# A change to a kernel

A Trainium2 kernel in raw Bass. Each change is traced through the code before it is run; then its result is given, and at the end why.

## The inputs

From the reference program:

~~~python
D_MODEL = 1024
BATCH = 1
SEQ = 512
DEPTH = 1
GRID_W = 64
CTX_LEN = 256
N_HEADS = 8
N_KV_HEADS = 2
HEAD_DIM = 64
WINDOW = 128
BLOCK = 128
ROPE_BASE = 10000.0
M_HEADS = 4
M_DIM = 128
CHUNK = 128
CONV_W = 3
ATT_WIDTH = N_HEADS * HEAD_DIM
KV_WIDTH = N_KV_HEADS * HEAD_DIM
M_WIDTH = M_HEADS * M_DIM
MIX_WIDTH = ATT_WIDTH + M_WIDTH
IN_SPLITS = (ATT_WIDTH, KV_WIDTH, KV_WIDTH, M_WIDTH, M_WIDTH, M_WIDTH, M_WIDTH, 4 * M_HEADS)
IN_COLS = sum(IN_SPLITS)
N_EXPERTS = 16
EXPERT_FF = 512
CAPACITY = 2
EPS = 1e-6
NEG = -1e30
f32 = jnp.float32
DEPTH_2 = 2
A_HEADS = 8
IDX_HEADS = 4
IDX_DIM = 64
TOPK_MAX = 256
B_HEADS = 4
B_VDIM = 2 * HEAD_DIM
D_A = A_HEADS * HEAD_DIM
D_B = B_HEADS * B_VDIM
FFN_HIDDEN = -(-8 * D_MODEL // (3 * 256)) * 256
ROPE_THETA = 10000.0
DENSE_Q_BLOCK = 128
SPARSE_Q_BLOCK = 32
POS_OFFSET_MAX = 4096
D_IN = sum(IN_WIDTHS)
_drawn_inputs = setup_inputs
def setup_inputs(seed=0):
    out = dict(first_inputs(seed))
    for name, value in second_inputs(seed + 1).items():
        if name != "x":
            out[name + "_2"] = value
    return out
def setup_inputs(seed=0):
    import zlib
    import numpy as np
    out = dict(_drawn_inputs(seed))
    spreads = {}
    factors = {'norm1_w': 6.505,
     'norm2_w': 5.445,
     'q_norm_w': 8.0,
     'k_norm_w': 8.0,
     'sink': 8.0,
     'mlstm_norm_w': 5.97,
     'a_q_norm_2': 8.0,
     'a_k_norm_2': 8.0,
     'idx_k_norm_2': 5.566,
     'b_q_norm_2': 5.604,
     'b_k_norm_2': 6.222,
     'b_subln_2': 12.657,
     'ffn_norm_2': 2.829}
    for name, (base, spread) in spreads.items():
        noise = np.random.default_rng([zlib.crc32(name.encode()), seed]).standard_normal(out[name].shape)
        drawn = base * np.exp(spread * noise) if base else spread * noise
        out[name] = __import__('jax').numpy.asarray(drawn.astype(out[name].dtype))
    for name, factor in factors.items():
        out[name] = (out[name] * factor).astype(out[name].dtype)
    return out
~~~

## The kernel

This version passes the check below. Parts that the changes do not touch are left out, as marked.

~~~python
import numpy as np
import concourse.bass as bass
from concourse import mybir
from contextlib import ExitStack
F32 = mybir.dt.float32
F32R = mybir.dt.float32r
I32 = mybir.dt.int32
ALU = mybir.AluOpType
ACT = mybir.ActivationFunctionType
X = mybir.AxisListType.X
NEG = -1e30
EPS = 1e-6
# ... lines 13 to 51 left out
class Signal:
    def __init__(self, sem):
        self.sem, self.n, self.at, self.counted = sem, 0, {}, False
    def up(self, ins, *events):
        self.n += 1
        ins.then_inc(self.sem, 1)
        for e in events:
            if self.counted:
                assert self.at[e] >= self.n, e
            else:
                self.at[e] = self.n
        return (self.sem, self.n)
    def __getitem__(self, event):
        return (self.sem, self.at[event] if self.counted else self.at.get(event, 0))
# ... lines 66 to 73 left out
class Queue:
    def __init__(self, e):
        self.e, self.met = e, {}
    def wait_ge(self, sem, value):
        if self.met.get(sem.name, 0) < value:
            self.e.wait_ge(sem, value)
            self.met[sem.name] = value
class Banks:
    def __init__(self, T, first=0, n=8, shared=None):
        self.T, self.i, self.first, self.n = T, 0, first, n
        self.held, self.emptied = (shared.held, shared.emptied) if shared else (set(), [[] for _ in range(8)])
    def one(self):
        b = self.i % self.n
        while self.first + b in self.held:
            b = (b + 1) % self.n
        self.i = b + 1
        self.held.add(self.first + b)
        return self.first + b
# ... lines 92 to 98 left out
    def clear(self, *banks):
        for b in banks:
            for signal, event in self.emptied[b]:
                self.T.wait_ge(*signal[event])
    def give(self, b, *events):
        self.held.discard(b)
        self.emptied[b] = events
# ... lines 106 to 108 left out
def body(nc, d, out, ctx):
    def sb(name, shape, dt=F32):
        return ctx.enter_context(nc.sbuf_tensor(name, shape, dt))
    def sem(name):
        return ctx.enter_context(nc.semaphore(name))
    PS = ctx.enter_context(nc.psum_tensor("PS", [128, 4096], F32))
    def ps(b, n=512, m=128):
        return PS[0:m, 512 * b:512 * b + n]
    cst = sb("cst", [128, CONSTS.shape[1]])
    def C(name, a=0, b=None, p=128, p0=0):
        o, w = CST[name]
        return cst[p0:p, o + a:o + (w if b is None else b)]
    ident = C("ident")
    XT = sb("XT", [128, 8, 512])
    OPH = sb("OPH", [128, 8, 512], F32R)
    OPL = sb("OPL", [128, 8, 512], F32R)
# ... lines 125 to 127 left out
    MOD = sb("MOD", [128, 96])
    SM = sb("SM", [128, 512])
    RC2 = sb("RC2", [128, 4, 64])
    RS2 = sb("RS2", [128, 4, 64])
    CO = sb("CO", [128, 4, 40])
    AC8 = sb("AC8", [128, 2, 64])
    DN = sb("DN", [128, 2, 16])
# ... lines 135 to 141 left out
    WHI, WLO = mem("WHI", 0, 3072, F32R), mem("WLO", 3072, 3072, F32R)
    AR1, RR1 = mem("AR1", 6144, 20664), mem("RR1", 26808, 4096, F32R)
# ... lines 144 to 152 left out
    def in_(t, o, n):
        return t[:, o:o + n]
# ... lines 155 to 161 left out
    def plan(w, per, ncols, split, wide=False, pad=None, own=None, pool=False):
        first = len(seq)
        for k0 in range(0, w.shape[0] // 128, per):
# ... lines 165 to 177 left out
            if split:
                m = 1024 if pad else m
                if own:
                    hi, lo = own
                else:
# ... lines 183 to 186 left out
                    hi, lo = WHI[:, 1024 * h:1024 * h + m], WLO[:, 1024 * h:1024 * h + m]
# ... lines 188 to 191 left out
        return list(range(first, len(seq)))
    def plan_row(w, ncols, pool=False):
        return plan(w, 2 if ncols > 256 else 4, ncols, True, pool=pool)
    def plan_col(w, pool=False):
# ... lines 196 to 203 stand in the diff
    J["mk"] = plan_col(w_in[:, 1280:1792])
# ... lines 205 to 212 stand in the diff
        if g < 8:
            J["gu", g] = [[both(w, g, 256 * n, 0) for n in range(4)] for w in (d["w_gate"], d["w_up"])]
        if g:
            J["dn", g - 1] = [[both(d["w_down"], g - 1, 256 * m, 512 * n) for m in range(2)] for n in range(2)]
# ... lines 217 to 220 left out
        for name, n0, n in ROWS2:
# ... lines 222 to 238 left out
    wsem = [sem(f"raw{i}") for i in range(NRAW + NRX)]
    s_vr, s_c, s_rb, s_bg, s_x, s_cx, s_out = (sem("s_" + n) for n in ("vr", "c", "rb", "bg", "x", "cx", "out"))
    s_cc, s_id = sem("s_cc"), sem("s_id")
    hi, lo_v, lo_p, zero_p = signal("hi"), signal("lo_v"), signal("lo_p"), signal("zero_p")
    lo = Either(lo_v, lo_p)
    prod, turned = signal("prod"), signal("turned")
    scored, weighed = signal("scored"), signal("weighed")
    summed = signal("summed")
    copy_v, copy_a = signal("copy_v"), signal("copy_a")
    copied = Either(copy_v, copy_a)
    set_v, set_a = signal("set_v"), signal("set_a")
# ... lines 250 to 252 left out
    split_a, split_v = signal("split_a"), signal("split_v")
    row_a, row_v, row_p = signal("row_a"), signal("row_v"), signal("row_p")
# ... lines 255 to 257 left out
    cell_v, cell_a, keyed = signal("cell_v"), signal("cell_a"), signal("keyed")
    added = signal("added")
# ... lines 260 to 313 left out
    CS = SM[:, 284:300].rearrange("p (a k) -> p k a", a=2)
    mod = MOD[:, :].rearrange("p (s k a) -> p s k a", s=6, k=8)
# ... lines 316 to 325 left out
    V1 = in_(AR1, 4096, 2064).rearrange("p (c h e) -> p c h e", c=4, h=4)
    CV1 = in_(AR1, 6160, 1032).rearrange("p (c h e) -> p c h e", c=2, h=4)
    MO = in_(AR1, 7192, 2048).rearrange("p (t n) -> p t n", t=4)
# ... lines 329 to 334 left out
    def pair(hl, k, a=0, b=512):
        return (hl[0][:, k, a:b], hl[1][:, k, a:b])
    HX1 = (OPH, OPL)
# ... lines 338 to 399 left out
    def programs(T, V, A, G, Y):
        B = Banks(T)
        D = Banks(T, 3, 4, B)
        PB = places
# ... lines 404 to 410 left out
        def act_hi(upto):
            while nxt["hi"] < min(upto, end["hi"]):
                q = seq[nxt["hi"]]
                nxt["hi"] += 1
                if not q.split:
                    continue
                A.wait_ge(wsem[q.slot], q.loaded)
                if q.half_before:
                    A.wait_ge(*prod["w", q.half_before.i])
                if q.pad:
                    A.wait_ge(*zero_p["hi", q.i])
                    h, s = widen(q, q.hi), widen(q, q.raw)
                    for k in range(8):
                        hi.up(A.e.activation(h[:, k], s[:, k], ACT.Copy), ("k", q.i, k), *([("w", q.i)] if k == 7 else []))
                else:
                    hi.up(A.e.activation(q.fhi, q.flat, ACT.Copy), ("w", q.i))
        def dve_lo(upto):
            while nxt["lo_v"] < min(upto, end["lo_v"]):
                q = seq[nxt["lo_v"]]
                nxt["lo_v"] += 1
                if not q.split or q.pool:
                    continue
                if q.pad:
                    V.wait_ge(*zero_p["lo", q.i])
                    h, l, s = widen(q, q.hi), widen(q, q.lo), widen(q, q.raw)
                    for k in range(8):
                        V.wait_ge(*hi["k", q.i, k])
                        lo_v.up(V.e.tensor_tensor(l[:, k], s[:, k], h[:, k].bitcast(F32), ALU.subtract),
                                *([("w", q.i)] if k == 7 else []))
                else:
                    V.wait_ge(*hi["w", q.i])
                    lo_v.up(V.e.tensor_tensor(q.flo, q.flat, q.fhi.bitcast(F32), ALU.subtract), ("w", q.i))
        def pool_lo(upto):
            while nxt["lo_p"] < min(upto, end["lo_p"]):
                q = seq[nxt["lo_p"]]
                nxt["lo_p"] += 1
                if not q.split:
                    continue
                if q.pad:
                    if q.half_before:
                        G.wait_ge(*prod["w", q.half_before.i])
                    zero = C("lmask", 0, 128).unsqueeze(1).to_broadcast([128, 8, 128])
                    zero_p.up(G.e.tensor_copy(q.hi, zero), ("hi", q.i))
                    zero_p.up(G.e.tensor_copy(q.lo, zero), ("lo", q.i))
                elif q.pool:
                    G.wait_ge(*hi["w", q.i])
                    lo_p.up(G.e.tensor_tensor(q.flo, q.flat, q.fhi.bitcast(F32), ALU.subtract), ("w", q.i))
        def take(i):
            q = seq[i]
            if q.split:
                T.wait_ge(*hi["w", i])
                T.wait_ge(*lo["w", i])
            else:
                T.wait_ge(wsem[q.slot], q.loaded)
            return q
        def mm3(o, a, b, first, last):
            T.e.matmul(o, a[0], b[0], start=first, stop=False)
            T.e.matmul(o, a[0], b[1], start=False, stop=False)
            return T.e.matmul(o, a[1], b[0], start=False, stop=last)
        def pe_rows(key, pieces, lhs, tiles, ncols, operand, emptied, after, between=lambda n: None):
# ... lines 471 to 530 left out
            root.up(A.e.activation(R_[:, 0:N], ps(PB[st], N), ACT.Sqrt, bias=C("eps"), scale=1.0 / 1024), st)
# ... lines 532 to 676 left out
        def act_setup():
# ... lines 678 to 690 left out
            A.wait_ge(*set_v["bg"])
# ... lines 692 to 697 left out
        def act_setup_late():
            for l in range(2):
                A.wait_ge(*set_v["lam", l])
                set_a.up(A.e.activation(LAM[:, 4 * l + 2:4 * l + 4], LAM[:, 4 * l:4 * l + 2], ACT.Exp), ("lam", l))
            A.wait_ge(*set_v["angle", 0])
            set_a.up(A.e.activation(RS2[:, :, 32:64], red[0], ACT.Sin), ("sin", 0))
            A.wait_ge(*set_v["angle", 1])
# ... lines 705 to 768 left out
        def pe_early():
            T.wait_ge(s_id, 16)
# ... lines 771 to 798 left out
        def act_early():
# ... lines 800 to 805 left out
            for st, N, src, name, R_ in (("x1", 512, XT, "xt", RST), ("c1", 256, CT, "ct", RSC)):
                if st == "c1":
                    A.wait_ge(*summed["x1", 7])
                for k in range(8):
                    A.wait_ge(*copied[name, k])
                    act_square(st, k, src, SQ1, N)
                    yield
# ... lines 813 to 852 stand in the diff
                MOD[:, 2 * m0:2 * m1].rearrange("p (m a) -> p m a", a=2),
                ps(mb)[:, 2 * m0:2 * m1].rearrange("p (m a) -> p m a", a=2),
                vc("bmod", m0, m1 - m0).unsqueeze(2).to_broadcast([128, m1 - m0, 2]), ALU.add), name)
            V.wait_ge(*t)
            for i, s, a, nm in arms:
                t = set_v.up(V.e.scalar_tensor_tensor(AC[:, i, :], mod[:, s, :, a], 1.0, vc(nm, 0, 8), ALU.add, ALU.mult),
                             ("ac", name))
            V.wait_ge(*t)
        def pe_mod():
# ... lines 862 to 903 stand in the diff
        SHIFT = {"x1": lambda k: mod[:, 0, k, 0:1], "c1": lambda k: mod[:, 0, k, 1:2], "x2": lambda k: mod[:, 3, k, 0:1]}
        BY = {"x1": lambda k: AC[:, 0, k:k + 1], "c1": lambda k: AC[:, 1, k:k + 1], "x2": lambda k: AC[:, 2, k:k + 1]}
        def dve_norms1():
            for k in range(8):
                V.wait_ge(*copied["xt", k])
                V.wait_ge(*copied["ct", k])
# ... lines 910 to 1139 left out
        def pe_block_turned(name, src, tidied, ring=B):
            T.wait_ge(*tidied)
            b = ring.one()
            ring.clear(b)
            for j in range(4):
                mm = T.e.transpose(ps(b)[:, 128 * j:128 * j + 128], src[:, 128 * j:128 * j + 128], ident)
            PB["blk", name] = b
            turned.up(mm, ("blk", name))
            ring.give(b, (split_v, name))
        def act_block_split(name, dst):
            A.wait_ge(*turned["blk", name])
            split_a.up(A.e.activation(dst, ps(PB["blk", name]).rearrange("p (g n) -> p g n", g=4), ACT.Copy), name)
        def dve_block_split(name, low, high):
            V.wait_ge(*split_a[name])
            split_v.up(V.e.tensor_tensor(low, ps(PB["blk", name]).rearrange("p (g n) -> p g n", g=4), high.bitcast(F32),
                                         ALU.subtract), name)
# ... lines 1156 to 1207 left out
                        copy_a.up(A.e.activation(MO[:, t, :], ps(PB["mo", t]), ACT.Sigmoid), ("mo", t))
# ... lines 1209 to 1291 left out
        def dve_tidy1(blk):
            a8 = AC8[:, blk % 2, :]
            V.wait_ge(*sank["a1", blk, 7])
# ... lines 1295 to 1298 left out
            V.wait_ge(*weighed["a1", 8 * blk + 7])
# ... lines 1300 to 1302 left out
        def act_att1():
            gates = act_gates()
            dense = act_between1()
            for s in range(36):
                if s < 32:
                    u = att1[s]
                    a8 = AC8[:, u.blk % 2, :]
                    if u.h == 0 and u.blk >= 2:
                        A.wait_ge(*tidy["a1", u.blk - 2])
# ... lines 1312 to 1333 left out
        def rows(dr, ap, a=0, n=1):
# ... lines 1335 to 1345 left out
            def step(ins, *events):
                V.wait_ge(*gate_v.up(ins, *events))
# ... lines 1348 to 1398 left out
        AB = SM[:, 468:500]
        WT = AR2[:, 0:4096].rearrange("p (d h c n) -> p d h c n", d=2, h=4, c=4)
        ST = in_(AR1, 15720, 1056).rearrange("p (d h e) -> p d h e", d=2, h=4)
        KS = in_(AR1, 17832, 512).rearrange("p (i n) -> p i n", i=4)
# ... lines 1403 to 1425 stand in the diff
                B.clear(b)
                for h in range(4):
                    T.wait_ge(*conv_a["mk" if name == "kr" else "cmk", h])
# ... lines 1429 to 1444 left out
            for dr in range(2):
                for h in range(4):
                    mm = T.e.matmul(ps(b)[:, 16 * dr + 4 * h:16 * dr + 4 * h + 4],
                                    C("ident", 32 * dr + h, 32 * dr + h + 1, 36).to_broadcast([36, 128]), aarg,
                                    start=True, stop=True)
# ... lines 1450 to 1455 stand in the diff
                b = B.one()
                B.clear(b)
                for c in range(4):
# ... lines 1459 to 1462 left out
                for dr in range(2):
                    b2 = B.one()
                    B.clear(b2)
                    PB["mb", dr, h] = b2
                    prod.up(T.e.matmul(ps(b2), C("ident", 32 * dr + h, 32 * dr + h + 1, 36).to_broadcast([36, 128]), MM,
# ... lines 1468 to 1477 stand in the diff
            for dr in range(2):
                for h in range(4):
                    b = B.one()
                    B.clear(b)
                    for c in range(2):
                        k = ("c", dr, h, c)
                        prod.up(T.e.matmul(ps(b, 129), pe_keyed(k), CV1[:, c, h, :], start=(c == 0), stop=(c == 1)), k,
# ... lines 1485 to 1495 stand in the diff
                    B.clear(a0, a0 + 1, b0, b0 + 1)
                    Aw = PS[:, 512 * a0:512 * a0 + 1024].rearrange("p (h e) -> p h e", h=4)
                    Bq = PS[:, 512 * b0:512 * b0 + 1024].rearrange("p (h e) -> p h e", h=4)
                    for h in range(4):
                        T.wait_ge(*cell_v["wt", dr, h])
                        T.e.matmul(Aw[:, h, 0:129], WT[:, dr, h, c, :], V1[:, c, h, :], start=True, stop=True)
# ... lines 1502 to 1529 stand in the diff
                up.up(V.e.tensor_copy(dst, src), name)
            else:
                up.up(A.e.activation(dst, src, ACT.Copy), name)
        def act_cells():
            A.wait_ge(*turned["blk", ("a1", 3)])
# ... lines 1535 to 1542 left out
            A.wait_ge(*cell_v["col"])
# ... lines 1544 to 1550 left out
            A.wait_ge(*prod["ab"])
            cell_a.up(A.e.activation(AB, ps(PB["ab"], 32), ACT.Exp), "ab")
            for h in range(4):
# ... lines 1554 to 1580 stand in the diff
                n = key_no[k]
                kind, dr, h, c = k
                if n >= 4:
                    G.wait_ge(*prod[KEYS[n - 4]])
                if kind == "c":
                    G.wait_ge(*copied["ckr", c])
                    G.wait_ge(*cell_a["col"])
                    src, w = CKR[:, c, h, :], ccol(dr, c)[:, h:h + 1]
                else:
                    x = chunk(dr, c)
# ... lines 1591 to 1601 stand in the diff
            V.wait_ge(*turned["blk", ("a1", 3)])
            for n, (name, src, dst, c) in enumerate(KEYROWS):
# ... lines 1604 to 1610 left out
            for dr in range(2):
                cell_v.up(V.e.tensor_copy(dst[:, 0, dr], c0[:, 0, :, 32 * dr:32 * dr + 4]), "col")
# ... lines 1613 to 1688 stand in the diff
            if gate is None:
                added.up(V.e.tensor_tensor(XT[:, m, :], XT[:, m, :], p, ALU.add), (key, m))
            else:
                added.up(V.e.scalar_tensor_tensor(XT[:, m, :], p, gate(m), XT[:, m, :], ALU.mult, ALU.add), (key, m))
        def dve_add_cols(key, columns, gate, stat):
            for c, pieces in enumerate(columns):
                for i in pieces:
                    dve_lo(i + 3)
                for m in (2 * c, 2 * c + 1):
                    dve_add(key, m, gate)
            if stat:
                dve_rstd(key, 512, RST)
        def act_add_cols(key, columns, SQ, stat):
            for c, pieces in enumerate(columns):
                for i in pieces:
                    act_hi(i + 3)
                if stat:
                    for m in (2 * c, 2 * c + 1):
                        A.wait_ge(*added[key, m])
                        act_square(key, m, XT, SQ, 512)
            if stat:
                act_root(key, 512, RST)
        def pe_add_cols(key, columns, rhs, operand, SQ, stat):
            def after(m):
                if stat and m:
                    pe_sum(key, m - 1, SQ, 512)
            pe_cols(key, columns, rhs, 512, operand, lambda m: [(added, (key, m))], after)
# ... lines 1716 to 1732 stand in the diff
        OH = RO[:, :].rearrange("p (t s) -> p t s", t=4)
        LG, AFF, MK, SL = (in_(FM, 8192 + 64 * i, 64).rearrange("p (t e) -> p t e", t=4) for i in range(4))
# ... lines 1735 to 1763 left out
        def pe_gather(k, hf):
            b = B.one()
            B.clear(b)
            for a in range(2):
                T.wait_ge(*copy_a["hr", k, a])
# ... lines 1769 to 1776 left out
        def copy_gathered(who, k, hf):
            if xg_copy(k) != who:
                return
            E = V if who == "v" else A
            E.wait_ge(*prod["xg", k, hf])
# ... lines 1782 to 1810 left out
        def copy_onehot(who, g):
            if oht_copy(g) != who:
                return
            E = V if who == "v" else A
            E.wait_ge(*turned["oht", g])
# ... lines 1816 to 1819 left out
        def pe_gate_up(g):
            PB["gu", g] = (B.one(), B.one())
            B.clear(*PB["gu", g])
            for j in range(2):
                b = PB["gu", g][j]
                for n, pieces in enumerate(J["gu", g][j]):
                    qs = [take(p) for p in pieces]
# ... lines 1827 to 1843 left out
        def copy_act(who, g):
            if ae_copy(g) != who:
                return
            E = V if who == "v" else A
            E.wait_ge(*turned["ae", g])
            if g >= 2:
                E.wait_ge(*prod["y", g - 2, 1])
# ... lines 1851 to 1855 left out
        def pe_down(g):
# ... lines 1857 to 1859 left out
            T.wait_ge(*copied["ae", g])
            for n in range(2):
                o = 512 * (b + n)
                for m, pieces in enumerate(J["dn", g][n]):
                    qs = [take(p) for p in pieces]
# ... lines 1865 to 2013 left out
            def step(ins, *events):
                V.wait_ge(*moe_v.up(ins, *events))
# ... lines 2016 to 2688 left out
        def pe_ffn(l):
            for f, (c0, c1) in enumerate(PARTS):
                for c, both in enumerate(J["ffi", l, f]):
                    bs = [[B.one() for _ in range(2)] for _ in range(2)]
# ... lines 2693 to 2713 left out
                def hidden(k):
                    T.wait_ge(*glu_a["hi", l, c0 + k])
                    T.wait_ge(*glu_v["lo", l, c0 + k])
                pe_add_cols(("ffo", l, f), J["ffo", l, f], lambda k: pair(AF, (c0 + k) % 20), hidden, SQ5, f == 1 and l == 0)
        def act_ffn(l):
            act_norm(("fn", l), HX1, 512, None, TMP5)
            for f, (c0, c1) in enumerate(PARTS):
                for c, both in enumerate(J["ffi", l, f]):
# ... lines 2722 to 2724 left out
                    for j in range(2):
                        m = c0 + 2 * c + j
                        A.wait_ge(*prod["fi", l, m, 0])
                        if m >= 2:
                            A.wait_ge(*glu_v["lo", l, m - 2])
# ... lines 2730 to 2735 left out
        def dve_ffn(l):
            dve_norm(("fn", l), HX1, XT, 512, lambda k: vc("fn", 8 * l + k), None, RST, TMP5)
            for f, (c0, c1) in enumerate(PARTS):
                for c, both in enumerate(J["ffi", l, f]):
# ... lines 2740 to 2742 left out
                    for j in range(2):
# ... lines 2744 to 2747 left out
                        V.wait_ge(*glu_a["hi", l, m])
# ... lines 2749 to 2752 left out
        def pe_result():
            for k in range(8):
                T.wait_ge(*added[("ffo", 1, 1), k])
# ... lines 2756 to 2830 left out
        def sync_engine():
            wide = False
            for q in seq:
                if q.before:
                    p = q.before
                    if p.split:
                        Y.wait_ge(*hi["w", p.i])
                        Y.wait_ge(*lo["w", p.i])
# ... lines 2839 to 2845 stand in the diff
            for t in range(4):
                for f in range(2):
                    Y.wait_ge(*copied["or", t, f])
# ... lines 2849 to 2851 left out
            Y.wait_ge(s_out, n)
# ... lines 2853 to 2882 left out
~~~

## The check

Each version is built for the chip and then run in the instruction-level simulator with its race detector on. The run must end, and the outputs must be finite and agree with the reference within bounds. A version can fail by a data race, a semaphore race, a deadlock, NaN or inf, wrong values, a read of memory that it has not written, or a refusal by the build. The simulator fills memory that was never written with NaN and refuses most reads of bytes that still belong to an earlier tile.

## Change 1, to the kernel above

~~~diff
--- before.py
+++ after.py
@@ -196,8 +196,9 @@
         return [plan(w[:, n0:n0 + 256], 4, 256, True, pool=pool) for n0 in range(0, w.shape[1], 256)]
     J = {}
     w_in = d["w_in"][0]
-    plan_mod = lambda g: plan(d["w_mod"][0][:, 1024 * g:1024 * g + 1024], 1, 1024, False)
-    J["mod"] = [plan_mod(g) for g in range(2)]
+    plan_mod = lambda pr: [[plan(d["w_mod"][0][128 * k:128 * k + 128, 1024 * g:1024 * g + 1024], 1, 1024, False)[0]
+                            for g in (2 * pr, 2 * pr + 1)] for k in range(8)]
+    J["mod"] = [plan_mod(0)]
     J["q"] = plan_row(w_in[:, 0:512], 512)
     J["mv"] = plan_row(w_in[:, 1792:2304], 512)
     J["kv"] = plan_row(w_in[:, 512:768], 256)
@@ -205,8 +206,9 @@
     J["gates"] = plan(w_in[:, 2816:2832], 8, 16, True, pad=4)
     J["mq"] = plan_col(w_in[:, 768:1280], pool=True)
     J["mo"] = plan_row(w_in[:, 2304:2816], 512, pool=True)
-    J["mod"] += [plan_mod(g) for g in range(2, 6)]
-    J["out"] = plan_col(d["w_out"][0])
+    J["mod"] += [plan_mod(1), plan_mod(2)]
+    J["out"] = [[plan(d["w_out"][0][512 * x:512 * x + 512, n0:n0 + 256], 4, 256, True, pool=(x == 0 and n0 > 0))[0]
+                 for n0 in range(0, 1024, 256)] for x in range(2)]
     J["router"] = plan(d["w_router"][0], 8, 16, True, pad=16, own=(RH[:, 0:1024], RH[:, 1024:2048]))
     both = lambda w, g, k0, n0: [plan(w[0, 2 * g + i, k0:k0 + 256, n0:n0 + 512], 2, 512, False, True)[0] for i in range(2)]
     for g in range(9):
@@ -813,40 +815,40 @@
                 act_root(st, N, R_)
                 yield
         def steps(early, p):
-            for _ in range(2 if p else 0):
+            for _ in range(5 if p else 0):
                 next(early, None)
         def quarter(g, q):
             return 32 * (2 * (g % 2) + q)
         def mod_rows(g):
-            return in_(AR1, 12032 + 1024 * g if g < 2 else 19400, 1024)[0:2]
-        def pe_mod_piece(g, k, b):
-            i = J["mod"][g][k]
-            w = take(i)
-            if k == 0:
-                B.clear(b)
+            return in_(AR1, (12032 if g < 2 else 18344) + 1024 * (g % 2), 1024)[0:2]
+        def pe_mod_piece(pr, k, b):
+            qs = [take(i) for i in J["mod"][pr][k]]
             for q in range(2):
+                for g, w in zip((2 * pr, 2 * pr + 1), qs):
+                    o = quarter(g, q)
+                    mm = T.e.matmul(PS[o:o + 2, 512 * b:512 * b + 512], CS[:, k, :], w.raw[:, 0, 512 * q:512 * q + 512],
+                                    start=(k == 0), stop=(k == 7))
+            prod.up(mm, *[("w", i) for i in J["mod"][pr][k]], *([("mod", pr)] if k == 7 else []))
+            PB["mod", pr] = b
+        def pe_mod_columns(pr, mb):
+            for g in (2 * pr, 2 * pr + 1):
+                for q in range(2):
+                    T.wait_ge(*copied["mod", g, q])
+                    for j in range(4 * q, 4 * q + 4):
+                        m = 8 * g + j
+                        mm = T.e.transpose(ps(mb)[:, 2 * m:2 * m + 2], mod_rows(g)[:, 128 * j:128 * j + 128], ident[0:2, 0:2])
+            return mm
+        def mod_copy(E, pr):
+            q = 0 if E is V else 1
+            E.wait_ge(*prod["mod", pr])
+            for g in (2 * pr, 2 * pr + 1):
                 o = quarter(g, q)
-                mm = T.e.matmul(PS[o:o + 2, 512 * b:512 * b + 512], CS[:, k, :], w.raw[:, 0, 512 * q:512 * q + 512],
-                                start=(k == 0), stop=(k == 7))
-            prod.up(mm, ("w", i), *([("mod", g)] if k == 7 else []))
-            PB["mod", g] = b
-        def pe_mod_columns(g, mb):
-            for q in range(2):
-                T.wait_ge(*copied["mod", g, q])
-                for j in range(4 * q, 4 * q + 4):
-                    m = 8 * g + j
-                    mm = T.e.transpose(ps(mb)[:, 2 * m:2 * m + 2], mod_rows(g)[:, 128 * j:128 * j + 128], ident[0:2, 0:2])
-            return mm
-        def mod_copy(E, g):
-            q = 0 if E is V else 1
-            o = quarter(g, q)
-            E.wait_ge(*prod["mod", g])
-            src = PS[o:o + 2, 512 * PB["mod", g]:512 * PB["mod", g] + 512]
-            dst = mod_rows(g)[:, 512 * q:512 * q + 512]
-            if E is V:
-                copy_v.up(V.e.tensor_copy(dst, src), ("mod", g, q))
-            else:
-                copy_a.up(A.e.activation(dst, src, ACT.Copy), ("mod", g, q))
+                src = PS[o:o + 2, 512 * PB["mod", pr]:512 * PB["mod", pr] + 512]
+                dst = mod_rows(g)[:, 512 * q:512 * q + 512]
+                if E is V:
+                    copy_v.up(V.e.tensor_copy(dst, src), ("mod", g, q))
+                else:
+                    copy_a.up(A.e.activation(dst, src, ACT.Copy), ("mod", g, q))
         def dve_mod_done(name, m0, m1, mb, arms):
             V.wait_ge(*turned[name])
             t = set_v.up(V.e.tensor_tensor(
@@ -862,42 +864,34 @@
             early = pe_early()
             mb = B.one()
             PB["modA"] = mb
-            bs = [B.one(), B.one()]
+            b = B.one()
             T.wait_ge(*set_a["cs"])
-            for p in range(16):
-                pe_mod_piece(p // 8, p % 8, bs[p // 8])
-                steps(early, p)
-                if p == 9:
-                    T.wait_ge(s_id, 16)
-                    pe_mod_columns(0, mb)
-                if p == 12:
+            for k in range(8):
+                pe_mod_piece(0, k, b)
+                steps(early, k)
+                if k == 6:
                     pe_vectors()
+            turned.up(pe_mod_columns(0, mb), "modA")
             for _ in early:
                 pass
-            turned.up(pe_mod_columns(1, mb), "modA")
-            for g in range(2):
-                B.give(bs[g], (copy_v, ("mod", g, 0)), (copy_a, ("mod", g, 1)))
+            B.give(b, *[(copied, ("mod", g, q)) for g in range(2) for q in range(2)])
             B.give(mb, (set_v, "modA"))
         def dve_mod():
             early = dve_early()
             set_v.up(V.e.memset(bg, 0.0), "bg")
-            for p in range(16):
-                if p == 8:
-                    mod_copy(V, 0)
-                if p == 13:
+            for k in range(8):
+                if k == 7:
                     dve_vectors()
-                steps(early, p)
-            mod_copy(V, 1)
+                steps(early, k)
+            mod_copy(V, 0)
             for _ in early:
                 pass
             dve_mod_done("modA", 0, 16, PB["modA"], [(0, 1, 0, "n1"), (1, 1, 1, "n1")])
         def act_mod():
             early = act_early()
-            for p in range(16):
-                if p == 8:
-                    mod_copy(A, 0)
-                steps(early, p)
-            mod_copy(A, 1)
+            for k in range(8):
+                steps(early, k)
+            mod_copy(A, 0)
             for _ in early:
                 pass
             A.wait_ge(*set_v["ac", "modA"])
@@ -1403,23 +1397,48 @@
         HFB = in_(AR1, 13672, 2048).rearrange("p (c h e) -> p c h e", c=4, h=4)
         HN = in_(AR1, 16776, 1056).rearrange("p (d h e) -> p d h e", d=2, h=4)
         KEYROWS = [("kr", KM, KRW, c) for c in range(4)] + [("ckr", CKM, CKR, c) for c in range(2)]
+        SQ3 = in_(AR1, 18344, 512).rearrange("p (h e) -> p h e", h=4)
         KEYS = [("c", dr, h, c) for dr in range(2) for h in range(4) for c in range(2)]
         KEYS += [("x", dr, h, i) for i in range(3) for dr in range(2) for h in range(4)]
         key_no = {k: i for i, k in enumerate(KEYS)}
         chunk = lambda dr, i: 3 - i if dr else i
         state_copy = lambda dr, h: "v" if (4 * dr + h) % 2 == 0 else "a"
+        CELLS = [(i, dr) for i in range(4) for dr in range(2)]
+        later = lambda n: chunk(CELLS[n][1], CELLS[n][0])
+        D2 = Banks(T, 6, 2, B)
         def pe_mod_rest():
-            for p in range(32):
-                pe_mod_piece(2 + p // 8, p % 8, 6)
-                yield
+            for pr in (1, 2):
+                for k in range(8):
+                    if pr == 2 and k == 0:
+                        for g in (2, 3):
+                            for q in range(2):
+                                T.wait_ge(*copied["mod", g, q])
+                    pe_mod_piece(pr, k, 7)
+                    yield
         def pe_keyed(k):
             T.wait_ge(*keyed[k])
             return KS[:, key_no[k] % 4, :]
+        def pe_out_first():
+            for c, i in enumerate(J["out"][0]):
+                q = take(i)
+                for j in range(2):
+                    m = 2 * c + j
+                    b = D2.one()
+                    D2.clear(b)
+                    for x in range(4):
+                        T.wait_ge(*split_v["a1", x])
+                    for k in range(4):
+                        mm = mm3(ps(b), (q.hi[:, k, 128 * j:128 * j + 128], q.lo[:, k, 128 * j:128 * j + 128]),
+                                 pair(HX1, k), k == 0, k == 3)
+                    prod.up(mm, ("oa", m), *([("w", i)] if j else []))
+                    PB["oa", m] = b
+                    D2.give(b, (added, ("oa", m)))
+                    yield
         def pe_cells():
             B.n = 6
             B.clear(6, 7)
             rest = pe_mod_rest()
-            PB["modB"] = 7
+            PB["modB"] = 6
             for n, (name, src, dst, c) in enumerate(KEYROWS):
                 next(rest)
                 b = B.one()
@@ -1450,6 +1469,7 @@
             PB["ab"] = b
             prod.up(mm, "ab")
             B.give(b, (cell_a, "ab"))
+            next(rest)
             for h in range(4):
                 T.wait_ge(*conv_a["mq", h])
             for h in range(4):
@@ -1468,10 +1488,9 @@
                                        start=True, stop=True), ("mb", dr, h))
                     B.give(b2, (cell_v, ("wide", dr, h)))
                 B.give(b, (cell_v, ("wt", 1, h)))
+                next(rest)
                 if h == 2:
-                    pe_mod_columns(2, 7)
-                for _ in range(3):
-                    next(rest)
+                    pe_mod_columns(1, 6)
             for t in range(6):
                 T.wait_ge(*copied["mv", t])
             T.wait_ge(*copy_v["ones"])
@@ -1485,11 +1504,13 @@
                                 *([("st", dr, h)] if c else []))
                     PB["st", dr, h] = b
                     B.give(b, (copied, ("st", dr, h)))
-                    if (dr, h) == (0, 3):
-                        pe_mod_columns(3, 7)
-                    next(rest)
-            for i in range(4):
-                for dr in range(2):
+                    next(rest, None)
+            for _ in rest:
+                pass
+            first = pe_out_first()
+            for n in range(11):
+                if n < 8:
+                    i, dr = CELLS[n]
                     c = chunk(dr, i)
                     a0 = B.two()
                     b0 = B.two()
@@ -1502,28 +1523,34 @@
                         T.wait_ge(*(copied["st", dr, h] if i == 0 else cell_v["state", dr, h, i - 1]))
                         mm = T.e.matmul(Bq[:, h, 0:129], QM[:, h, 128 * c:128 * c + 128], ST[:, dr, h, 0:129],
                                         start=True, stop=True)
-                    PB["cell", dr, i] = (a0, b0)
-                    prod.up(mm, ("cell", dr, i))
+                    PB["cell", n] = (a0, b0)
+                    prod.up(mm, ("cell", n))
                     for x in (a0, a0 + 1, b0, b0 + 1):
-                        B.give(x, (cell_v, ("num", dr, i)))
+                        B.give(x, (cell_v, ("num", n)))
                     if i < 3:
                         for h in range(4):
                             k = ("x", dr, h, i)
-                            b = B.one()
-                            B.clear(b)
-                            prod.up(T.e.matmul(ps(b, 129), pe_keyed(k), V1[:, c, h, :], start=True, stop=True), k)
-                            PB["upd", dr, h, i] = b
-                            B.give(b, (cell_v, ("state", dr, h, i)))
-                    if (i, dr) == (2, 0):
-                        pe_mod_columns(4, 7)
-                    next(rest, None)
-            turned.up(pe_mod_columns(5, 7), "modB")
+                            if h % 2 == 0:
+                                b = B.one()
+                                B.clear(b)
+                            PB["upd", n, h] = 512 * b + 256 * (h % 2)
+                            prod.up(T.e.matmul(PS[:, PB["upd", n, h]:PB["upd", n, h] + 129], pe_keyed(k), V1[:, c, h, :],
+                                               start=True, stop=True), k)
+                            if h % 2:
+                                B.give(b, (cell_v, ("state", dr, h, i)))
+                    if n == 0:
+                        turned.up(pe_mod_columns(2, 6), "modB")
+                        B.give(7, *[(copied, ("mod", g, q)) for g in (4, 5) for q in range(2)])
+                        B.give(6, (set_v, "modB"))
+                        D2.i = 1
+                    if n < 6:
+                        next(first)
+                elif n < 10:
+                    next(first)
+                if n >= 7:
+                    x = later(n - 3)
+                    pe_block_turned(("m1", x), HFB[:, x].rearrange("p h e -> p (h e)"), cell_v["mixed", x])
             B.n = 8
-            B.give(6, (copy_v, ("mod", 5, 0)), (copy_a, ("mod", 5, 1)))
-            B.give(7, (set_v, "modB"))
-            for n, c in enumerate((1, 2, 0, 3)):
-                pe_block_turned(("m1", c), HFB[:, c].rearrange("p h e -> p (h e)"),
-                                (cell_v if c % 2 else keyed)["mixed", c])
         def copy_cell(E, up, name, dst, src, ready):
             E.wait_ge(*ready)
             if E is V:
@@ -1554,27 +1581,34 @@
                 for dr in range(2):
                     A.wait_ge(*cell_v["wide", dr, h])
                     cell_a.up(A.e.activation(WT[:, dr, h], WT[:, dr, h], ACT.Exp), ("wt", dr, h))
-                if h == 1:
-                    mod_copy(A, 2)
+                if h == 0:
+                    mod_copy(A, 1)
+            act_hi(J["out"][0][2])
             for dr in range(2):
                 for h in range(4):
                     if state_copy(dr, h) == "a":
                         copy_cell(A, copy_a, ("st", dr, h), ST[:, dr, h, 0:129], ps(PB["st", dr, h], 129), prod["st", dr, h])
-                    if (dr, h) == (0, 0):
-                        mod_copy(A, 3)
-                    if (dr, h) == (1, 3):
-                        mod_copy(A, 4)
-            mod_copy(A, 5)
-            for n, c in enumerate((1, 2, 0, 3)):
-                s = in_(AR1, 18344 + 512 * (c % 2), 512).rearrange("p (h e) -> p h e", h=4)
-                co = CO[:, c, :]
-                A.wait_ge(*cell_v["hsum", c])
-                if n >= 2:
-                    A.wait_ge(*cell_v["msq", {0: 2, 3: 1}[c]])
-                cell_a.up(A.e.activation(s, HFB[:, c], ACT.Square), ("msq", c))
-                A.wait_ge(*cell_v["msq", c])
-                cell_a.up(A.e.activation(co[:, 10:14], co[:, 0:4], ACT.Sqrt, bias=C("eps"), scale=1.0 / 128), ("mroot", c))
-                act_block_split(("m1", c), OPH[:, 4:8, 128 * c:128 * c + 128])
+            mod_copy(A, 2)
+            for n in range(11):
+                if n < 8:
+                    i, dr = CELLS[n]
+                    c = chunk(dr, i)
+                    A.wait_ge(*cell_v["one", n])
+                    for h in range(4):
+                        o = HFB[:, c, h, :] if n < 4 else HN[:, dr, h, 0:128]
+                        cell_a.up(A.e.activation(o, HN[:, dr, h, 0:128], ACT.Copy, scale=DN[:, dr, 8 + h:9 + h]), ("own", n))
+                    act_hi(J["out"][0][min(n, 3)] + 1 if n < 4 else J["out"][1][n - 4] + 1)
+                if 5 <= n < 9:
+                    x = later(n - 1)
+                    co = CO[:, x, :]
+                    A.wait_ge(*cell_v["hsum", x])
+                    for h in range(4):
+                        t = cell_a.up(A.e.activation(SQ3[:, h, :], HFB[:, x, h, :], ACT.Square, accum_out=co[:, h:h + 1]))
+                    A.wait_ge(*t)
+                    cell_a.up(A.e.activation(co[:, 10:14], co[:, 0:4], ACT.Sqrt, bias=C("eps"), scale=1.0 / 128), ("mroot", x))
+                if n >= 7:
+                    x = later(n - 3)
+                    act_block_split(("m1", x), OPH[:, 4:8, 128 * x:128 * x + 128])
         def pool_cells():
             G.wait_ge(*turned["blk", ("a1", 3)])
             for k in KEYS:
@@ -1591,11 +1625,8 @@
                     G.wait_ge(*copied["kr", x])
                     src, w = KRW[:, x, h, :], col(3, dr, x)[:, h:h + 1]
                 keyed.up(G.e.tensor_scalar(KS[:, n % 4, :], src, w, None, ALU.mult), k)
-            for c in (2, 0):
-                G.wait_ge(*cell_v["mnorm", c])
-                G.wait_ge(*row_p["mo", 3])
-                keyed.up(G.e.tensor_tensor(HFB[:, c], HFB[:, c], MO[:, c, :].rearrange("p (h e) -> p h e", h=4), ALU.mult),
-                         ("mixed", c))
+                if kind == "x" and h == 3 and (c, dr) != (2, 1):
+                    pool_lo(J["out"][0][min(2 * c + dr + 1, 3)] + 1)
         def dve_cells():
             def step(ins, *events):
                 V.wait_ge(*cell_v.up(ins, *events))
@@ -1613,76 +1644,80 @@
             V.wait_ge(*cell_v["col"])
             V.wait_ge(*cell_a["col"])
             step(V.e.tensor_scalar(COL[:, 32:64], COL[:, 32:64], MS, None, ALU.mult), "dec")
-            for h in range(4):
-                for dr in range(2):
+            for n in range(10):
+                if n < 8:
+                    h, dr = n // 2, n % 2
                     V.wait_ge(*prod["mb", dr, h])
                     for c in range(4):
                         cell_v.up(V.e.scalar_tensor_tensor(
                             WT[:, dr, h, c, :], ps(PB["mb", dr, h])[:, 128 * c:128 * c + 128], col(0, dr, c)[:, h:h + 1],
                             (C("cmask", 384, 512) if dr else C("lmask", 256, 384)), ALU.add, ALU.min), ("wide", dr, h))
+                if n >= 2:
+                    h, dr = n // 2 - 1, n % 2
                     V.wait_ge(*cell_a["wt", dr, h])
                     V.wait_ge(*prod["kq", h])
                     cell_v.up(V.e.scalar_tensor_tensor(
                         WT[:, dr, h].rearrange("p c n -> p (c n)"), ps(PB["kq", h]), MS,
                         WT[:, dr, h].rearrange("p c n -> p (c n)"), ALU.mult, ALU.mult), ("wt", dr, h))
-                if h == 1:
-                    mod_copy(V, 2)
+                if n == 3:
+                    mod_copy(V, 1)
+            dve_lo(J["out"][0][0] + 1)
             for dr in range(2):
                 for h in range(4):
                     if state_copy(dr, h) == "v":
                         copy_cell(V, copy_v, ("st", dr, h), ST[:, dr, h, 0:129], ps(PB["st", dr, h], 129), prod["st", dr, h])
-                    if (dr, h) == (0, 0):
-                        mod_copy(V, 3)
-                    if (dr, h) == (1, 3):
-                        mod_copy(V, 4)
-            seen = set()
-            for i in range(4):
-                for dr in range(2):
+            mod_copy(V, 2)
+            for n in range(11):
+                if n < 8:
+                    i, dr = CELLS[n]
                     c = chunk(dr, i)
-                    a0, b0 = PB.get(("cell", dr, i), (0, 0))
+                    a0, b0 = PB.get(("cell", n), (0, 0))
                     Aw = PS[:, 512 * a0:512 * a0 + 1024].rearrange("p (h e) -> p h e", h=4)
                     Bq = PS[:, 512 * b0:512 * b0 + 1024].rearrange("p (h e) -> p h e", h=4)
                     hn, dn = HN[:, dr, :, 0:129], DN[:, dr, :]
-                    V.wait_ge(*prod["cell", dr, i])
+                    V.wait_ge(*prod["cell", n])
+                    if n >= 2:
+                        V.wait_ge(*cell_a["own", n - 2])
                     step(V.e.tensor_tensor(hn, Bq[:, :, 0:129], col(1, dr, c).unsqueeze(2).to_broadcast([128, 4, 129]),
                                            ALU.mult))
-                    step(V.e.tensor_tensor(hn, hn, Aw[:, :, 0:129], ALU.add), ("num", dr, i))
+                    step(V.e.tensor_tensor(hn, hn, Aw[:, :, 0:129], ALU.add), ("num", n))
                     step(V.e.scalar_tensor_tensor(dn[:, 0:4], HN[:, dr, :, 128], -1.0, HN[:, dr, :, 128], ALU.mult, ALU.max))
                     step(V.e.tensor_tensor(dn[:, 4:8], dn[:, 0:4], col(2, dr, c), ALU.max))
-                    step(V.e.reciprocal(dn[:, 8:12], dn[:, 4:8]))
-                    by = dn[:, 8:12].unsqueeze(2).to_broadcast([128, 4, 128])
-                    if c not in seen:
-                        step(V.e.tensor_tensor(HFB[:, c], hn[:, :, 0:128], by, ALU.mult))
-                    else:
-                        step(V.e.tensor_tensor(hn[:, :, 0:128], hn[:, :, 0:128], by, ALU.mult))
-                        step(V.e.tensor_tensor(HFB[:, c], HFB[:, c], hn[:, :, 0:128], ALU.add), ("hsum", c))
-                    seen.add(c)
+                    cell_v.up(V.e.reciprocal(dn[:, 8:12], dn[:, 4:8]), ("one", n))
                     if i < 3:
+                        V.wait_ge(*cell_a["ab"])
                         for h in range(4):
                             o = 16 * dr + 4 * h + c
                             V.wait_ge(*prod["x", dr, h, i])
-                            V.wait_ge(*cell_a["ab"])
                             if i == 0:
                                 V.wait_ge(*copied["st", dr, h])
                             cell_v.up(V.e.scalar_tensor_tensor(
-                                ST[:, dr, h, 0:129], ST[:, dr, h, 0:129], AB[:, o:o + 1], ps(PB["upd", dr, h, i], 129),
+                                ST[:, dr, h, 0:129], ST[:, dr, h, 0:129], AB[:, o:o + 1],
+                                PS[:, PB["upd", n, h]:PB["upd", n, h] + 129] if ("upd", n, h) in PB else PS[:, 0:129],
                                 ALU.mult, ALU.add), ("state", dr, h, i))
-                    if (i, dr) == (2, 1):
-                        mod_copy(V, 5)
-            dve_mod_done("modB", 16, 48, 7, [(2, 4, 0, "n2")])
-            for c in (1, 2, 0, 3):
-                s = in_(AR1, 18344 + 512 * (c % 2), 512).rearrange("p (h e) -> p h e", h=4)
-                n, co = HFB[:, c], CO[:, c, :]
-                V.wait_ge(*cell_a["msq", c])
-                step(V.e.tensor_reduce(co[:, 0:4], s, X, ALU.add), ("msq", c))
-                V.wait_ge(*cell_a["mroot", c])
-                step(V.e.reciprocal(co[:, 20:24], co[:, 10:14]))
-                step(V.e.tensor_tensor(n, n, co[:, 20:24].unsqueeze(2).to_broadcast([128, 4, 128]), ALU.mult), ("mnorm", c))
-                if c % 2:
+                    if n == 0:
+                        dve_mod_done("modB", 16, 48, 6, [(2, 4, 0, "n2")])
+                if 5 <= n < 9:
+                    x = later(n - 1)
+                    V.wait_ge(*cell_a["own", n - 1])
+                    cell_v.up(V.e.tensor_tensor(HFB[:, x], HFB[:, x], HN[:, CELLS[n - 1][1], :, 0:128], ALU.add), ("hsum", x))
+                if 6 <= n < 10:
+                    x = later(n - 2)
+                    co = CO[:, x, :]
+                    V.wait_ge(*cell_a["mroot", x])
+                    step(V.e.reciprocal(co[:, 20:24], co[:, 10:14]))
                     V.wait_ge(*row_p["mo", 3])
-                    step(V.e.tensor_tensor(n, n, MO[:, c, :].rearrange("p (h e) -> p h e", h=4), ALU.mult), ("mixed", c))
-                cols = slice(128 * c, 128 * c + 128)
-                dve_block_split(("m1", c), OPL[:, 4:8, cols], OPH[:, 4:8, cols])
+                    for h in range(4):
+                        cell_v.up(V.e.scalar_tensor_tensor(HFB[:, x, h, :], HFB[:, x, h, :], co[:, 20 + h:21 + h],
+                                                           MO[:, x, 128 * h:128 * h + 128], ALU.mult, ALU.mult), ("mixed", x))
+                if n < 6 or 8 <= n < 10:
+                    dve_add("oa", n if n < 6 else n - 2, lambda m: mod[:, 2, m, 0:1])
+                if 4 <= n < 8:
+                    dve_lo(J["out"][1][n - 4] + 1)
+                if n >= 7:
+                    x = later(n - 3)
+                    cols = slice(128 * x, 128 * x + 128)
+                    dve_block_split(("m1", x), OPL[:, 4:8, cols], OPH[:, 4:8, cols])
         def dve_add(key, m, gate):
             V.wait_ge(*prod[key, m])
             p = ps(PB[key, m])
@@ -1716,17 +1751,17 @@
             if stat:
                 pe_sum(key, 7, SQ, 512)
         SQO = in_(AR1, 18344, 1024).rearrange("p (i n) -> p i n", i=2)
+        OUT1 = [[i] for i in J["out"][1]]
         def pe_out():
             def mixed(k):
-                for x in [("a1", i) for i in range(4)] if k < 4 else [("m1", i) for i in range(4)]:
-                    T.wait_ge(*split_v[x])
-            pe_add_cols("out", J["out"], lambda k: pair(HX1, k), mixed, SQO, True)
+                for i in range(4):
+                    T.wait_ge(*split_v["m1", i])
+            pe_add_cols("out", OUT1, lambda k: pair(HX1, 4 + k), mixed, SQO, True)
         def act_out():
-            A.wait_ge(*cell_v["msq", 0])
-            A.wait_ge(*cell_v["msq", 3])
-            act_add_cols("out", J["out"], SQO, True)
+            A.wait_ge(*cell_a["mroot", 0])
+            act_add_cols("out", OUT1, SQO, True)
         def dve_out():
-            dve_add_cols("out", J["out"], lambda m: mod[:, 2, m, 0:1], True)
+            dve_add_cols("out", OUT1, lambda m: mod[:, 2, m, 0:1], True)
         TMP3 = in_(FM, 9728, 1024).rearrange("p (i n) -> p i n", i=2)
         XG = in_(FM, 0, 8192).rearrange("p (k s) -> p k s", k=8)
         OHT = RT[:, :].rearrange("p (g n) -> p g n", g=8)
@@ -2839,7 +2874,7 @@
                     else:
                         Y.wait_ge(*prod["w", p.i])
                 elif q.slot >= NRAW and not wide:
-                    Y.wait_ge(*prod["w", J["out"][0][1]])
+                    Y.wait_ge(*prod["w", J["out"][1][0]])
                     wide = True
                 Y.e.dma_start(q.raw, q.src.rearrange("(k p) n -> p k n", p=128)).then_inc(wsem[q.slot], 16)
             n = 0
~~~

### Trace

1. The hunks, in order.
 - Plans: `plan_mod(pr)` gives eight pairs of pieces, k-major. `J["out"]` becomes two row halves `x` of four pieces each, and the `x == 0, n0 > 0` pieces go to Pool for `lo`.
 - Mod helpers: four quarters share one bank, `mod_rows` for g >= 2 moves to AR1 18344, and early steps go from 2 to 5.
 - `pe_mod`, `dve_mod`, `act_mod`: 8 trips, one accumulation bank, and the separate `T.wait_ge(s_id, 16)` goes.
 - Cells, PE: bank 7 accumulates mod, bank 6 takes the columns. `pe_out_first` uses ring `D2` (banks 6, 7). The block transposes move into an 11-trip loop.
 - Cells, ACT, Pool, DVE: `own`, `mroot`, `hsum`, `mixed`, `oa` and most of the ACT and DVE weight splits are spread over the same 11 trips; Pool's stand in its loop over `KEYS`.
 - `pe_out`, `act_out`, `dve_out` use only `J["out"][1]`; the sync gate becomes `J["out"][1][0]`.

2. Is one bank legal for the four mod groups? `quarter(g, q)` gives 0, 32, 64, 96 and each output has 2 rows, so each group has its own quadrant. The Trainium skill's PSUM page states that first_mm clears only the bank's written quadrants, so no group clears another. `mod_copy` gives DVE q=0 (quadrants 0 and 2) and ACT q=1 (quadrants 1 and 3), so their reads never meet in a quadrant. Closed.

3. The removed `T.wait_ge(s_id, 16)`: `pe_early` has it as its first statement and is stepped from k=1, before `pe_mod_columns(0, mb)`. Closed. Whether 5 steps per trip keep the three early generators in phase depends on omitted yields; that stays open.

4. Mod pairs in `pe_cells`. Trips of `rest`: 6 in KEYROWS, 1 after "ab", 1 at h=0, so pr=1 ends at h=0. At h=1 the ninth trip waits for the copies of g=2,3.
 ACT makes its copies after `wt` of h=0. DVE makes them at n=3, which needs `mb` of h=1, issued before that trip. No cycle. pr=2 restarts bank 7 only after those copies. It takes k=0,1,2 by h=3 and k=7 at the fifth state matmul.
 `mod_rows(4)`, `mod_rows(5)` overwrite rows 2 and 3 after `prod["mod", 2]`, a later matmul than the h=2 transposes. The Trainium skill's TensorE page has matmuls complete in program order. Closed.

5. Does `act_hi(J["out"][0][2])` before the state copies stall PE? It converts out[0][0] and out[0][1]. Their loads stand behind the mod pieces on the sync queue. The last mod pair is consumed at the fifth state matmul. Six banks serve the first six states without a state copy, so the loads are not held by the blocked ACT. Closed.

6. SQ3 (18344 to 18856) lies over `mod_rows(4)`. ACT first writes it at n=5 after `cell_v["hsum", x]`. DVE raises that after `dve_mod_done("modB")` at n=0, which waited for `turned["modB"]`. Closed.

7. Which weight halves are live during the cell loop? A split piece without `own` uses `WHI[:, 1024 * h:1024 * h + m]`, and WHI is 3072 columns. An out piece has m = 4 * 256 = 1024, so three pieces fit. `act_hi` waits for `prod["w", q.half_before.i]` before refilling.
 PE consumption: `pe_out_first` raises `("w", i)` only at j=1. Trips n=0..5 run m=0..5, n=8 runs m=6, n=9 runs m=7. So out[0][0] is released at n=1, out[0][1] at n=3, out[0][2] at n=5, out[0][3] only at n=9. All of out[1] is consumed in `pe_out`, after the cells.

8. ACT's refills. n=2 converts out[0][2]. n=3 converts out[0][3] into a space freed at PE n=1. n=4 converts out[1][0], freed at PE n=3. n=5 converts out[1][1], freed at PE n=5.
 n=6 calls `act_hi(J["out"][1][2] + 1)`. The three spaces then hold out[0][3], out[1][0], out[1][1], none consumed before PE n=9. So ACT at n=6 waits for out[0][3], that is for m=7 at PE trip 9. The lines assigning `h` are left out, but four live 1024-column pieces cannot fit in 3072 whatever the rotation.

9. Can PE reach trip 9 while ACT stands there? At n=8 PE runs `next(first)` for m=6 and then, with x = later(5) = chunk(1, 2) = 1, `pe_block_turned(("m1", x), ..., cell_v["mixed", x])`, whose first act is `T.wait_ge(*tidied)`.
 `("mixed", 1)` comes from DVE at n=7 (`x = later(n - 2)`), after `V.wait_ge(*cell_a["mroot", x])`. ACT raises `("mroot", later(5))` at n=6 (`x = later(n - 1)`), and that block follows the `act_hi` call of the same trip.
 The circle: ACT n=6 waits for PE n=9; PE n=8 waits for DVE n=7; DVE n=7 waits for the mroot behind ACT's own wait.

10. Is there a second closure of it? DVE at n=6 ends with `dve_lo(J["out"][1][2] + 1)`, which waits for `hi["w", i]` of out[1][2], the very conversion ACT has not issued. DVE therefore never reaches n=7 at all.

11. Could out[1][2] have been converted earlier, so that n=6 is empty? `nxt["hi"]` is monotone, but any earlier call meets the same full spaces. Could `end["hi"]` stop short of it? Its setting is left out. DVE's wait at n=6 and PE's `take` need that conversion, and no printed line limits it.

12. Does trip n=7 give PE a way past? PE n=7 waits for `("mixed", later(4))`, from DVE n=6, which needs `mroot` from ACT n=5. That one arrives, so PE passes trip 7, issues m=6 and then stops at the block wait of trip 8. m=6 carries no `"w"` event.

13. Remaining places. D2 banks 6 and 7 are given with `(set_v, "modB")` and the mod copies; `D2.i = 1` starts on bank 7, and DVE performs `dve_mod_done` before its first `dve_add`. The paired updates at offsets 0 and 256 of a bank take 129 columns each, within 512, and neither accumulates. The `scalar_tensor_tensor` of `mixed` has SBUF operands only. These close.

14. The finding is steps 8 to 10: a wait cycle among ACT, PE and DVE that every schedule meets, since each edge is program order or a printed wait. The unseen phase of the early generators (step 3) is only possible and would also show as a hang. The forecast is a deadlock in the cell loop.

Verdict before the run: it deadlocks (chance of passing: 7 in 100).

### Result

The version failed with a data race.

~~~text
PsumBankConflict: PSUM bank conflict (core 0): DVE READ(PS) and the earlier PE WRITE(PS) both use PSUM bank 4, partitions 0-31, and nothing orders them: the earlier instruction is PE instruction #1522 and engine DVE is only synchronized with PE instructions through #1521.
Prior Instruction I-1962 :  PE Matmult wait:S[keyed]>=18 out=[dt.float32@PS_set+2304:[[4096, 128], [1, 129]]] in=[dt.float32@AR1_51_set+4225:[[20664, 128], [1, 129]], dt.float32@AR1_51_set+17960:[[20664, 128], [1, 128]]] start_tensor_calc=True stop_tensor_calc=True tile_size=(128, 128) tile_position=(0, 0)  update:S[prod]++1
Current Instruction I-12565 : DVE TensorScalarPtr wait:S[copy_v]>=43 out=[dt.float32@AR1_51_set+15720:[[20664, 128], [1, 129]]] in=[dt.float32@AR1_51_set+15720:[[20664, 128], [1, 129]], dt.float32@SM_set+468:[[512, 128], [1, 1]], dt.float32@PS_set+2048:[[4096, 128], [1, 129]]] op0=AluOpType.mult reverse0=False op1=AluOpType.add reverse1=False apply_transpose=False is_tensor_scalar_addr=False is_scalar_tensor_tensor=True is_tensor_tensor_scan=False negate_second_output=False  update:S[cell_v]++1
~~~

## Trying a fix

DVE reads PS+2048 (bank 4, first half) while PE matmul #1522 writes PS+2304, the same bank's second half. The DVE line is the state update: SM+468 is `AB` column 0, so dr=0, h=0, i=0. The PE line has V1 column 4225 = 4096 + 129 and waits keyed>=18, which is `KEYS[17]` = ("x", 0, 1, 0). The change packed heads h and h+1 into one bank, but DVE still waits only for `prod["x", dr, h, i]`, matmul #1521. Step 13 checked widths, not simultaneous access. Each even head's read must follow the odd head's matmul; odd heads already do. Waiting there keeps the packing.

Steps 8 to 10 also leave a hang: out[1][2] needs out[0][3]'s space at ACT n=6. Its conversions are therefore left to `act_out` and `dve_out`.

~~~diff
--- before.py
+++ after.py
@@ -1598,5 +1598,5 @@
                         o = HFB[:, c, h, :] if n < 4 else HN[:, dr, h, 0:128]
                         cell_a.up(A.e.activation(o, HN[:, dr, h, 0:128], ACT.Copy, scale=DN[:, dr, 8 + h:9 + h]), ("own", n))
-                    act_hi(J["out"][0][min(n, 3)] + 1 if n < 4 else J["out"][1][n - 4] + 1)
+                    act_hi(J["out"][0][min(n, 3)] + 1 if n < 4 else J["out"][1][min(n - 4, 1)] + 1)
                 if 5 <= n < 9:
                     x = later(n - 1)
@@ -1689,5 +1689,5 @@
                         for h in range(4):
                             o = 16 * dr + 4 * h + c
-                            V.wait_ge(*prod["x", dr, h, i])
+                            V.wait_ge(*prod["x", dr, h | 1, i])
                             if i == 0:
                                 V.wait_ge(*copied["st", dr, h])
@@ -1714,5 +1714,5 @@
                     dve_add("oa", n if n < 6 else n - 2, lambda m: mod[:, 2, m, 0:1])
                 if 4 <= n < 8:
-                    dve_lo(J["out"][1][n - 4] + 1)
+                    dve_lo(J["out"][1][min(n - 4, 1)] + 1)
                 if n >= 7:
                     x = later(n - 3)
~~~

With `h | 1` both writes of a bank precede its first read, and the odd matmul waits for nothing that the even state update supplies, so no circle arises. Capping the in-loop conversions at out[1][1] lets ACT raise `mroot` and PE reach m=7; `act_add_cols` then converts out[1][2] and out[1][3] through `i + 3`. The left-out yields of the early generators and the moved `mod_rows` remain the risk, though the run already got past the early part. Chance of passing: 66 in 100.

The patched version failed with a data race.

~~~text
RaceCondition: Single-core race (core 0)
WRITE(AR1_51) without proper synchronization with prior op READ(AR1_51) which is DVE instruction #457, but this WRITE is only synchronized with DVE instructions through #452.
Prior Instruction I-12679 : DVE TensorTensor wait:S[cell_a]>=37 out=[dt.float32@AR1_51_set+14696:[[20664, 128], [1, 512]]] in=[dt.float32@AR1_51_set+14696:[[20664, 128], [1, 512]], dt.float32@AR1_51_set+16776:[[20664, 128], [132, 4], [1, 128]]] op=AluOpType.add  update:S[cell_v]++1
Current Instruction I-12685 : DVE TensorTensor wait:S[prod]>=137 out=[dt.float32@AR1_51_set+16776:[[20664, 128], [132, 4], [1, 129]]] in=[dt.float32@PS_set+1024:[[4096, 128], [256, 4], [1, 129]], dt.float32@SM_set+368:[[512, 128], [1, 4], [0, 129]]] op=AluOpType.mult  update:S[cell_v]++1
~~~

### A second try, on top of the first

The first try's race is gone; this one, which it hid, is new. DVE #457 is the `hsum` add at n=5: output 14696 = 13672 + 1024 is `HFB[:, 2]`, and its second input, 16776, is `HN` for dr=0. The later write is the first `hn` multiply of n=6, cell (3, 0), to the same 16776. Counting back over four state updates makes #452 the reciprocal `("one", 5)`, which DVE knows through ACT's conversion of out[1][1], awaited by `dve_lo`. Program order alone does not count as synchronization between these two DVE instructions. The change raises `hsum` by plain `cell_v.up`; at n=6 and 7 the `step` in the `mixed` block covers it, but at n=5 that block does not run. The add must be waited for: `step` supplies it.

~~~diff
--- before.py
+++ after.py
@@ -1701,5 +1701,5 @@
                     x = later(n - 1)
                     V.wait_ge(*cell_a["own", n - 1])
-                    cell_v.up(V.e.tensor_tensor(HFB[:, x], HFB[:, x], HN[:, CELLS[n - 1][1], :, 0:128], ALU.add), ("hsum", x))
+                    step(V.e.tensor_tensor(HFB[:, x], HFB[:, x], HN[:, CELLS[n - 1][1], :, 0:128], ALU.add), ("hsum", x))
                 if 6 <= n < 10:
                     x = later(n - 2)
~~~

`step` raises the same event and makes DVE wait for its own add, which needs nothing further from another engine, so neither a circle nor a changed count arises. The other reuses of `HN`, `DN` and `ST` on DVE each have a later `step` between them. The second adds into `XT` are ordered through PE's ring waits and the squares. The left-out `pe_cols` and the later phases remain the risk. Chance of passing: 72 in 100.

The patched version passed the check.

The pass bears out both race repairs and shows the capped conversions cause no hang; no run reached the uncapped circle, and the patched version was not run on a chip. The patch removes both reported races. The wait for the odd head is needed; the added `step` is needed by the check only at n=5, because at n=6 to 8 the `step` of the `mixed` block follows anyway. The patch gives up converting out[1][2] and out[1][3] inside the cell loop, and each even head's update now waits for its odd neighbour's matmul. The forecast that `XT` is "ordered through PE's ring waits and the squares" rests partly on the left-out `pe_cols`.

## Why change 1 failed

The deciding rule is in the Trainium skill's PSUM page: a TensorE write and a VectorE read in the same bank and quadrant collide even at disjoint columns. The chip raises `PSUM_COLLISION` and the reader mostly gets wrong data, so on the chip the result would be harmed when the two overlap. Before the change each head had its own bank from `B.one()`, so the per-head wait was enough.

The second fault is a write after a read on one engine. The race detector asks for a wait that reaches the earlier read. Before the change the addition into `HFB` was itself a `step`, so no later multiply could start ahead of it. Harm on a chip is not shown for this order, a read and then a write on one engine, so the added `step` may only satisfy the check.

The trace in hindsight. Step 13 went wrong. It closed the pairs with "take 129 columns each, within 512, and neither accumulates". That tests space and written bits, and assumes that disjoint columns suffice. Step 2 had already applied the quadrant rule to the mod copies. Setting `512 * b + 256 * (h % 2)` beside `prod["x", dr, h, i]` would have shown PE writing head 1 while DVE reads head 0.

No step compared the plain `cell_v.up` of `hsum` with the `step` it replaced. Listing each read of `HN` beside the next write to it would have shown the trip with no wait between that reaches the read.

Step 14 forecast a deadlock from a circle at n = 6, but the pair conflicts at n = 0, and the race ended the run. The circle of steps 8 to 10 holds on a recount of the printed lines and is likely a further fault, though the lines that set `half_before` and `end` are left out. No run met it: the first try already removed it with `min(n - 4, 1)` in the `act_hi` and `dve_lo` calls, which the patched version keeps.

To carry over. When a change packs two results into one PSUM bank, check that every VectorE or ScalarE read of the bank is ordered, before or after, with every matmul into the same bank and quadrant, not only with the one that wrote the columns read. When a change drops a wait after an instruction, check the next write to what that instruction reads, on the same engine too.
